# A change to a kernel

A Trainium2 kernel in Tile. Each change is traced through the code before it is run; then its result is given, and at the end why.

## The inputs

From the reference program:

~~~python
D_MODEL = 2048
BATCH = 1
SEQ = 256
DEPTH = 1
GRID_W = 64
CTX_LEN = 256
EPS = 1e-6
ATT_HEADS = 16
ATT_KV_HEADS = 4
ATT_GROUP = ATT_HEADS // ATT_KV_HEADS
ATT_HEAD_DIM = 128
ATT_WIDTH = ATT_HEADS * ATT_HEAD_DIM
ATT_KV_WIDTH = ATT_KV_HEADS * ATT_HEAD_DIM
WINDOW = 128
Q_BLOCK = 128
ROPE_BASE = 10000.0
HG_HEADS = 16
HG_EXPAND = 128
HG_HEAD_V = 128
HG_FDIM = HG_HEADS * HG_EXPAND
HG_VDIM = HG_HEADS * HG_HEAD_V
CHUNK = 64
LB_REST_INIT = 1.5
N_BRANCH = 2
OFF_ATT_Q = 0
OFF_ATT_K = OFF_ATT_Q + ATT_WIDTH
OFF_ATT_V = OFF_ATT_K + ATT_KV_WIDTH
OFF_ATT_G = OFF_ATT_V + ATT_KV_WIDTH
OFF_HG_Q = OFF_ATT_G + ATT_WIDTH
OFF_HG_FF = OFF_HG_Q + HG_FDIM
OFF_HG_FB = OFF_HG_FF + HG_FDIM
OFF_HG_I = OFF_HG_FB + HG_FDIM
OFF_HG_G = OFF_HG_I + HG_VDIM
OFF_MERGE = OFF_HG_G + HG_VDIM
IN_COLS = OFF_MERGE + N_BRANCH * D_MODEL
kernel_name = 'hybrid_hgrn2_swa_sink_block'
_drawn_inputs = setup_inputs
def setup_inputs(seed: int = 0) -> dict:
    key = jax.random.key(seed)
    ks = jax.random.split(key, 17)
    f32 = jnp.float32
    nrm = lambda k, shape: jax.random.normal(k, shape, dtype=f32)
    return {
        'x': nrm(ks[0], (BATCH, SEQ, D_MODEL)),
        'c': nrm(ks[1], (BATCH, D_MODEL)),
        'ctx': nrm(ks[2], (BATCH, CTX_LEN, D_MODEL)),
        'c_ctx': nrm(ks[3], (D_MODEL,)),
        'w_ada': nrm(ks[4], (DEPTH, D_MODEL, 3 * D_MODEL)) * (0.5 * D_MODEL ** -0.5),
        'b_ada': nrm(ks[5], (DEPTH, 3 * D_MODEL)) * 0.02,
        'norm_gain': 1.0 + 0.02 * nrm(ks[6], (DEPTH, D_MODEL)),
        'w_in': nrm(ks[7], (DEPTH, D_MODEL, IN_COLS)) * D_MODEL ** -0.5,
        'b_merge': nrm(ks[8], (DEPTH, N_BRANCH, D_MODEL)) * 0.02,
        'lb_logits_fwd': (0.1 * nrm(ks[9], (DEPTH + 1, HG_FDIM))).at[-1].add(LB_REST_INIT),
        'lb_logits_bwd': (0.1 * nrm(ks[10], (DEPTH + 1, HG_FDIM))).at[-1].add(LB_REST_INIT),
        'hgrn_norm_gain': 1.0 + 0.02 * nrm(ks[11], (DEPTH, HG_VDIM)),
        'w_o_hgrn': nrm(ks[12], (DEPTH, HG_VDIM, D_MODEL)) * HG_VDIM ** -0.5,
        'sink_logits': nrm(ks[13], (DEPTH, ATT_HEADS)) * 0.5,
        'w_o_attn': nrm(ks[14], (DEPTH, ATT_WIDTH, D_MODEL)) * ATT_WIDTH ** -0.5,
        'w_out': nrm(ks[15], (DEPTH, D_MODEL, D_MODEL)) * D_MODEL ** -0.5,
        'final_norm_gain': 1.0 + 0.02 * nrm(ks[16], (D_MODEL,)),
    }
def setup_inputs(seed=0):
    import zlib
    import numpy as np
    out = dict(_drawn_inputs(seed))
    spreads = {}
    factors = {'ctx': 6.502,
     'c_ctx': 3.121,
     'b_ada': 5.965,
     'norm_gain': 8.0,
     'b_merge': 21.596,
     'lb_logits_fwd': 2.936,
     'lb_logits_bwd': 2.984,
     'hgrn_norm_gain': 39.943,
     'sink_logits': 8.0,
     'final_norm_gain': 8.418}
    for name, (base, spread) in spreads.items():
        noise = np.random.default_rng([zlib.crc32(name.encode()), seed]).standard_normal(out[name].shape)
        drawn = base * np.exp(spread * noise) if base else spread * noise
        out[name] = jnp.asarray(drawn.astype(out[name].dtype))
    for name, factor in factors.items():
        out[name] = (out[name] * factor).astype(out[name].dtype)
    return out
~~~

## The kernel

This version passes the check below. Parts that the changes do not touch are left out, as marked.

~~~python
from contextlib import ExitStack
import concourse.bass as bass
import concourse.tile as tile
from concourse import mybir
from concourse._compat import with_exitstack
F32 = mybir.dt.float32
F32R = mybir.dt.float32r
U8 = mybir.dt.uint8
AF = mybir.ActivationFunctionType
ALU = mybir.AluOpType
PSUM = bass.MemoryType.PSUM
P = 128
D = 2048
T = 256
KT = D // P
HD = 128
EPS = 1e-6
NEG = -3.0e38
PRIO = 100000
C_Q, C_K, C_V, C_G = 0, 2048, 2560, 3072
C_HQ, C_FF, C_FB, C_HI, C_HG = 5120, 7168, 9216, 11264, 13312
C_MA, C_MB = 15360, 17408
K_ID = 0
K_COS = 128
K_SIN = K_COS + 2 * HD
K_TRI = K_SIN + 2 * HD
K_END = K_TRI + 2 * P
LEVELS = (1, 2, 4, 8, 16, 32, 64)
@with_exitstack
def block_kernel(ctx: ExitStack, tc: tile.TileContext, x, c, cx, c_ctx, w_ada, b_ada, norm_gain, w_in,
# ... lines 31 to 33 left out
    def pl(name, bufs=1, **kw):
        return tc.tile_pool(name=name, bufs=bufs, **kw)
    base = ctx.enter_context(pl("base"))
    wp = ctx.enter_context(pl("wp"))
    pj = ctx.enter_context(pl("pj", 4, space=PSUM))
    ps = ctx.enter_context(pl("ps", 1, space=PSUM))
    def row_bcast(src, n):
        return bass.AP(src.tensor, src.offset, [[0, P], [1, n]])
    def wload(w, row0, nk, col0, ncol, rp=None):
        raw = (rp or wp).tile([P, 1024], F32, tag="raw", name="raw", bufs=4)
        rv = raw[:, : len(col0) * nk * ncol].rearrange("p (g k c) -> p g k c", g=len(col0), k=nk)
        for g, co in enumerate(col0):
            nc.sync.dma_start(rv[:, g], w[row0: row0 + nk * P, co: co + ncol].rearrange("(k p) c -> p k c", p=P))
        return raw, rv
    def wchunk(w, row0, nk, col0, ncol):
        cl = col0 if isinstance(col0, tuple) else (col0,)
        raw, rv = wload(w, row0, nk, cl, ncol)
        h = wp.tile([P, 1024], F32R, tag="wh", name="wh", bufs=3)
        lo = wp.tile([P, 1024], F32R, tag="wl", name="wl", bufs=3)
        n = len(cl) * nk * ncol
        with tc.high_priority(PRIO):
            act.activation(h[:, :n], raw[:, :n], AF.Copy)
            dve.tensor_tensor(lo[:, :n], raw[:, :n], h[:, :n].bitcast(F32), op=ALU.subtract)
        parts = [(h[:, g * nk * ncol: (g + 1) * nk * ncol].rearrange("p (k c) -> p k c", k=nk),
                  lo[:, g * nk * ncol: (g + 1) * nk * ncol].rearrange("p (k c) -> p k c", k=nk)) for g in range(len(cl))]
        return parts if isinstance(col0, tuple) else parts[0]
    def mm3(o, s, m, first, last):
        pe.matmul(o, s[0], m[0], start=first, stop=False)
        pe.matmul(o, s[0], m[1], start=False, stop=False)
        pe.matmul(o, s[1], m[0], start=False, stop=last)
    def bank(name="pj"):
        return pj.tile([P, 512], F32, tag="pj", name=name)
    def proj_tok(w, col0, src, toks, also=None):
        banks = [bank() for _ in toks]
        for k0 in range(0, KT, 2):
            h, lo = wchunk(w, k0 * P, 2, col0, 512)
            for i, t in enumerate(toks):
                for j in range(2):
                    mm3(banks[i], src(k0 + j, t), (h[:, j, :], lo[:, j, :]), k0 + j == 0, k0 + j == KT - 1)
            if also:
                also(k0)
        return banks
    def proj_col_chunk(banks, ch, k0, ntok, nk=4, j0=0):
        h, lo = ch
        for i in range(2):
            cs = slice(i * P, (i + 1) * P)
            for j in range(j0, j0 + nk):
                kt = k0 + j
                mm3(banks[i][:, :ntok], (h[:, j, cs], lo[:, j, cs]), (xH[:, kt, :ntok], xL[:, kt, :ntok]),
                    kt == 0, kt == KT - 1)
    def proj_col(w, col0, ntok):
        banks = [bank() for _ in range(2)]
        for k0 in range(0, KT, 4):
            proj_col_chunk(banks, wchunk(w, k0 * P, 4, col0, 256), k0, ntok)
        return banks
    cs = base.tile([P, K_END], F32, name="cs")
    ident = cs[:, K_ID: K_ID + P]
    mk = base.tile([P, 8, P], U8, name="mk")
    mhalf = base.tile([P, 8], F32, name="mhalf")
    pool.memset(mhalf, -0.5)
    ones = base.tile([P, P], F32, name="ones")
    pool.memset(ones, 1.0)
    zeros = base.tile([P, T], F32, name="zeros")
    pool.memset(zeros, 0.0)
    xH = base.tile([P, KT, 512], F32R, tag="xH", name="xH")
    xL = base.tile([P, KT, 512], F32R, tag="xL", name="xL")
    bH = base.tile([P, KT, T], F32R, name="bH")
    bL = base.tile([P, KT, T], F32R, name="bL")
    cols = base.tile([P, P], F32, name="cols")
    lbc = base.tile([P, 4, 16], F32, name="lbc")
    turn = [0]
    def alt():
        turn[0] ^= 1
        return f"al{turn[0] + 1}"
    def rstd_of(ss, n, rs):
        w = ss.shape[1]
        pool.tensor_scalar(rs, ss, 1.0 / n, EPS, op0=ALU.mult, op1=ALU.add)
        pool.tensor_tensor(rs, rs, mhalf[:, :w], op=ALU.pow)
    def x_st(kt, t):
        sl = slice(t * P, (t + 1) * P)
        return xH[:, kt, sl], xL[:, kt, sl]
    def ada_unit(u, rp, cT):
        pa = ps.tile([P, 512], F32, tag="al1", name="pa")
        for k0 in range(0, KT, 4):
# ... lines 118 to 121 left out
        part = rp.tile([P, 256], F32, tag="part", name="part", bufs=2)
        act.activation(part, pa[:, :256], AF.Copy)
        tq = ps.tile([P, 512], F32, tag="tp", name="tq")
        for q in range(2):
            pe.transpose(tq[:, q * P: (q + 1) * P], part[:, q * P: (q + 1) * P], ident)
        red = rp.tile([P, 2, 2], F32, tag="red", name="red", bufs=2)
        dve.tensor_reduce(red, tq[:, :256].rearrange("p (q g r) -> p q r g", q=2, g=4)[:, :, 0:2, :],
                          mybir.AxisListType.X, ALU.add)
        return red
    def gate_chunk(acc, g, k0):
        wr = wload(w_ada, k0 * P, 2, (4096 + 512 * g,), 512)[1][:, 0]
        for j in range(2):
            cc = cg[:, k0 + j: k0 + j + 1]
            if k0 + j == 0:
                dve.tensor_scalar(acc, wr[:, j, :], cc, None, op0=ALU.mult)
            else:
                dve.scalar_tensor_tensor(acc, wr[:, j, :], cc, acc, op0=ALU.mult, op1=ALU.add)
    def gate_end(acc, g):
        tq = ps.tile([P, 512], F32, tag="tp", name="tqg")
        for q in range(4):
            pe.transpose(tq[:, q * P: (q + 1) * P], acc[:, q * P: (q + 1) * P], ident)
        red = base.tile([P, 4], F32, tag="redg", name="redg")
        dve.tensor_reduce(red, tq.rearrange("p (q k) -> p q k", q=4), mybir.AxisListType.X, ALU.add)
        gv = gcol[:, 4 * g: 4 * g + 4]
        dve.tensor_tensor(gv, red, gv, op=ALU.add)
    cg = base.tile([P, KT], F32, name="cg")
    gcol = base.tile([P, KT], F32, name="gcol")
    with pl("st", reuse_waits="tile") as st:
        cT = st.tile([P, KT, 32], F32, name="cT")
        rows = st.tile([P, P], F32, name="rows")
        crow = st.tile([48, P], F32, name="crow")
        rv = lambda a: a.rearrange("(r p) -> r p", p=P)
        with tc.high_priority(3 * PRIO):
# ... lines 155 to 158 left out
            csig = st.tile([32, P], F32, name="csig")
            act.activation(csig, crow[:32], AF.Sigmoid)
            dve.tensor_tensor(crow[:32], csig, crow[:32], op=ALU.mult)
            tp = ps.tile([P, 512], F32, tag="tp", name="tp")
# ... lines 163 to 167 left out
        xr = [st.tile([P, D], F32, tag=f"xr{i}", name=f"xr{i}") for i in range(4)]
# ... lines 169 to 174 left out
        tp = ps.tile([P, 512], F32, tag="tp", name="tp")
        pe.transpose(tp[:, :P], rows, ident)
        dve.tensor_copy(cols, tp[:, :P])
        ssx = st.tile([P, 4], F32, name="ssx")
        ssy = st.tile([P, 4, 4], F32, name="ssy")
        rsx = st.tile([P, 4], F32, name="rsx")
        def load_x():
            for i in range(4):
                with tc.high_priority(2 * PRIO):
                    nc.sync.dma_start(xr[i], (x if i < 2 else cx)[(i % 2) * P: (i % 2 + 1) * P, :])
        def scale_x():
            for i in range(4):
                for n in range(4):
                    sq = base.tile([P, 512], F32, tag="sm", name="sq", bufs=2)
                    act.activation(sq, xr[i][:, n * 512: (n + 1) * 512], AF.Square, accum_out=ssy[:, i, n: n + 1])
                dve.tensor_reduce(ssx[:, i: i + 1], ssy[:, i, :], mybir.AxisListType.X, ALU.add)
                rstd_of(ssx[:, i: i + 1], D, rsx[:, i: i + 1])
                dve.tensor_scalar(xr[i], xr[i], rsx[:, i: i + 1], None, op0=ALU.mult)
        mod = st.tile([P, 2, KT, 2], F32, name="mod")
        def modulation(u, s):
            with tc.high_priority(2 * PRIO):
                modulation_(u, s)
        def modulation_(u, s):
            red = ada_unit(8 * s + u, st, cT)
            bcol = cols[:, 16 * s + 2 * u: 16 * s + 2 * u + 2].unsqueeze(2).to_broadcast([P, 2, 2])
            mv = mod[:, s, 2 * u: 2 * u + 2, :]
            dve.tensor_tensor(mv, red, bcol, op=ALU.add)
            if s == 1:
                dve.tensor_scalar(mv, mv, 1.0, None, op0=ALU.add)
                ngc = cols[:, 32 + 2 * u: 34 + 2 * u].unsqueeze(2).to_broadcast([P, 2, 2])
                dve.tensor_tensor(mv, mv, ngc, op=ALU.mult)
        def bounds():
            l4 = cols[:, 48:112].rearrange("p (d r h) -> p d r h", d=2, r=2)
            lm = st.tile([P, 2, 16], F32, name="lm")
            le = st.tile([P, 2, 2, 16], F32, name="le")
# ... lines 210 to 217 left out
            mkf = wp.tile([P, 1024], F32, tag="raw", name="mkf", bufs=4)
# ... lines 219 to 224 left out
        first = [(bank(), bank()), (bank(), bank()),
                 tuple(ps.tile([P, 512], F32, tag=tg, name="pf") for tg in ("o", "al2"))]
        for u in range(8):
# ... lines 228 to 235 left out
            for kt in range(2 * u, 2 * u + 2):
                tk = ps.tile([P, 512], F32, tag="tp", name="tk")
                for i in range(4):
                    pe.transpose(tk[:, i * P: (i + 1) * P], xr[i][:, kt * P: (kt + 1) * P], ident)
                xm = base.tile([P, 512], F32, tag="sm", name="xm", bufs=2)
                for i in range(2):
                    ts_ = slice(i * T, (i + 1) * T)
                    dve.tensor_scalar(xm[:, ts_], tk[:, ts_], mod[:, 1, kt, i: i + 1], mod[:, 0, kt, i: i + 1],
                                      op0=ALU.mult, op1=ALU.add)
                act.activation(xH[:, kt, :], xm, AF.Copy)
                dve.tensor_tensor(xL[:, kt, :], xm, xH[:, kt, :].bitcast(F32), op=ALU.subtract)
            proj_col_chunk(first[0], ch[0], 2 * u, 512, 2)
            proj_col_chunk(first[1], ch[1], 2 * u, 512, 2)
            proj_col_chunk(first[2], ch2, 4 * (u // 2), 512, 2, 2 * (u % 2))
    with pl("hg", reuse_waits="tile") as hp:
        def forget(banks, d, h0, F):
            for i in range(2):
                sg = base.tile([P, 512], F32, tag="sm", name="sg", bufs=2)
                act.activation(sg, banks[i], AF.Sigmoid)
                dve.tensor_scalar(F[:, i, :], sg, lbc[:, 2 + d, h0 + i: h0 + i + 1],
                                  lbc[:, d, h0 + i: h0 + i + 1], op0=ALU.mult, op1=ALU.add)
        def pair(g, p, v, vc, gate, F, banks_q):
            h0 = 4 * g + 2 * p
            hs = slice(2 * p * HD, (2 * p + 2) * HD)
            A = hp.tile([P, 4, 512], F32, tag="A", name="A")
            E = hp.tile([P, 2, 2, T], F32, tag="AT", name="E")
            qT = hp.tile([P, 512], F32, tag="qT", name="qT")
            ksum = hp.tile([P, 512], F32, tag="ksum", name="ksum")
            def v3(ap):
                return ap.rearrange("p (h t) -> p h t", h=2)
            for d in range(2):
                act.activation(v3(A[:, 3 * d, :]), F[d][:, :, 0:T], AF.Identity, scale=-1.0, bias=1.0)
# ... lines 268 to 277 left out
            wT = hp.tile([P, 8, P], F32, tag="TT", name="wT")
            for d in range(2):
                tw = ps.tile([P, 512], F32, tag="tp", name="tw")
# ... lines 281 to 284 left out
            S = hp.tile([P, 2, 2, HD], F32, tag="S", name="S")
            sb = ps.tile([P, 512], F32, tag=alt(), name="sb")
# ... lines 287 to 293 left out
            for i in range(2):
                sg = base.tile([P, 512], F32, tag="sm", name="sgq", bufs=2)
# ... lines 296 to 300 left out
            AT = hp.tile([P, 8, P], F32, tag="AT", name="AT")
            dg = ps.tile([P, 512], F32, tag=alt(), name="dg")
# ... lines 303 to 306 left out
            TT = hp.tile([P, 1024], F32, tag="TT", name="TT")
# ... lines 308 to 310 left out
            def mix(a0, da, t0, nt, b):
                return bass.AP(Af.tensor, Af.offset + a0 * 512 + t0,
                               [pst, [2 * b, nt // (2 * b)], [da * 512 + b, 2], [1, b]])
            b = 1
            while b <= 128:
                al = ps.tile([P, 512], F32, tag=alt(), name="al")
                if b < 128:
                    Km = hp.tile([P, 512], F32, tag="Km", name="Km", bufs=2)
# ... lines 319 to 361 left out
            ob = ps.tile([P, 2, 2, HD], F32, tag="o", name="ob")
# ... lines 363 to 372 left out
            ss = hp.tile([P, 4], F32, tag="ss", name="ss", bufs=2)
            rs = hp.tile([P, 4], F32, tag="rs", name="rs", bufs=2)
            ot = hp.tile([P, 2, 2, HD], F32, tag="ot", name="ot")
# ... lines 376 to 384 left out
            to = ps.tile([P, 2, 2, HD], F32, tag="tp", name="to")
# ... lines 386 to 394 left out
        for g in range(4):
            for p in range(2):
                h0 = 4 * g + 2 * p
                F = [None if h0 == 2 and d == 0 else
                     hp.tile([P, 2, 512], F32, tag=f"F{d}", name=f"F{d}", bufs=2 - d) for d in range(2)]
                if g == 0 and p == 0:
                    F1 = hp.tile([P, 2, 512], F32, tag="F0", name="F1", bufs=2)
# ... lines 402 to 410 left out
                if p == 0:
                    acc = hp.tile([P, 512], F32, tag="acc", name="acc")
                    bv = proj_tok(w_in, C_HI + 512 * g, x_st, range(4), lambda k0: gate_chunk(acc, g, k0))
                    v = hp.tile([P, 2, 512], F32, tag="v", name="v")
                    vc = hp.tile([P, 2, 512], F32, tag="vc", name="vc")
                    for t in range(4):
                        act.activation((v if t < 2 else vc)[:, t % 2, :], bv[t], AF.Copy)
                    gate_end(acc, g)
                    bg = proj_tok(w_in, C_HG + 512 * g, x_st, range(2))
                    gate = hp.tile([P, 2, 512], F32, tag="gate", name="gate")
                    for t in range(2):
                        sg = base.tile([P, 512], F32, tag="sm", name="sgg", bufs=2)
                        act.activation(sg, bg[t], AF.Sigmoid)
                        dve.tensor_tensor(gate[:, t, :], bg[t], sg, op=ALU.mult)
                banks_q = proj_col(w_in, C_HQ + h0 * HD, T)
                pair(g, p, v, vc, gate, F, banks_q)
    def b_st(kt, t):
        sl = slice(t * P, (t + 1) * P)
        return bH[:, kt, sl], bL[:, kt, sl]
    mg = ctx.enter_context(pl("mg", reuse_waits="tile"))
    y = mg.tile([P, 2, D], F32, name="y")
    def merge_gate(col0, n, row):
        bm = proj_tok(w_in, col0 + n * 512, x_st, range(2))
        bb = base.tile([P, 512], F32, tag="bb", name="bb", bufs=2)
        nc.scalar.dma_start(bb, row_bcast(b_merge[row: row + 1, n * 512: (n + 1) * 512], 512))
        res = []
        for t in range(2):
            sg = base.tile([P, 512], F32, tag="sm", name="sm", bufs=2)
            dve.tensor_tensor(sg, bm[t], bb, op=ALU.add)
            act.activation(sg, sg, AF.Sigmoid)
            res.append(sg)
        return res
    for n in range(4):
        sg = merge_gate(C_MA, n, 0)
        by = proj_tok(w_oh, n * 512, b_st, range(2))
        for t in range(2):
            dve.tensor_tensor(y[:, t, n * 512: (n + 1) * 512], by[t], sg[t], op=ALU.mult)
    with pl("at", reuse_waits="tile") as at:
        kT = at.tile([P, 4, 512], F32, name="kT")
        va = at.tile([P, 4, 512], F32, name="va")
        sk = at.tile([P, 16], F32, name="sk")
        nc.scalar.dma_start(sk, row_bcast(sink, 16))
        def rope(dst, src, t):
            cos = cs[:, K_COS + t * HD: K_COS + (t + 1) * HD].unsqueeze(1).to_broadcast([P, 4, HD])
            dve.tensor_tensor(dst, src.rearrange("p (h d) -> p h d", h=4), cos, op=ALU.mult)
            tmp = base.tile([P, 4, 2, 2, 32], F32, tag="bb", name="rt", bufs=2)
            sv = src.rearrange("p (h a s d) -> p h a s d", h=4, a=2, s=2)
            sn = cs[:, K_SIN + t * HD: K_SIN + (t + 1) * HD].rearrange("p (a s d) -> p a s d", a=2, s=2)
            for s in range(2):
                dve.tensor_tensor(tmp[:, :, :, s, :], sv[:, :, :, 1 - s, :],
                                  sn[:, :, s, :].unsqueeze(1).to_broadcast([P, 4, 2, 32]), op=ALU.mult)
            tf = tmp.rearrange("p h a s d -> p h (a s d)")
            dve.tensor_tensor(dst, dst, tf, op=ALU.add)
        bk = proj_tok(w_in, C_K, x_st, range(4))
        for t in range(4):
            kr = at.tile([P, 4, HD], F32, tag="qr", name="kr", bufs=2)
            if t < 2:
                rope(kr, bk[t], t)
            else:
                act.activation(kr, bk[t].rearrange("p (h d) -> p h d", h=4), AF.Copy)
            tk = ps.tile([P, 512], F32, tag="tp", name="tkk")
            for j in range(4):
                pe.transpose(tk[:, j * P: (j + 1) * P], kr[:, j, :], ident)
            act.activation(kT[:, :, t * P: (t + 1) * P], tk.rearrange("p (j t) -> p j t", j=4), AF.Copy)
        bv = proj_tok(w_in, C_V, x_st, range(4))
        for t in range(4):
            act.activation(va[:, t, :], bv[t], AF.Copy)
        for j in range(4):
            bq = proj_tok(w_in, C_Q + 512 * j, x_st, range(2))
            qT = at.tile([P, 2, 4, P], F32, tag="qT", name="qTa", bufs=2)
            for t in range(2):
                qr = at.tile([P, 4, HD], F32, tag="qr", name="qr", bufs=2)
                rope(qr, bq[t], t)
                tk = ps.tile([P, 512], F32, tag="tp", name="tkq")
                for i in range(4):
                    pe.transpose(tk[:, i * P: (i + 1) * P], qr[:, i, :], ident)
                act.activation(qT[:, t, :, :].rearrange("p h t -> p (h t)"), tk, AF.Copy, scale=HD ** -0.5)
            bg = proj_tok(w_in, C_G + 512 * j, x_st, range(2))
            ga = at.tile([P, 2, 512], F32, tag="ga", name="ga")
            for t in range(2):
                sg = base.tile([P, 512], F32, tag="sm", name="sga", bufs=2)
                act.activation(sg, bg[t], AF.Sigmoid)
                dve.tensor_tensor(ga[:, t, :], bg[t], sg, op=ALU.mult)
            for t in range(2):
                ob = ps.tile([P, 4, HD], F32, tag="o", name="oba")
                mx = at.tile([P, 4, 4], F32, tag="mx", name="mx", bufs=2)
                tri = cs[:, K_TRI + t * P: K_TRI + (t + 1) * P]
                for i in range(4):
                    h = 4 * j + i
                    s_ = ps.tile([P, 512], F32, tag=alt(), name="s")
                    pe.matmul(s_, qT[:, t, i, :], kT[:, j, :], start=True, stop=True)
                    mt = s_[:, (1 - t) * P: (2 - t) * P]
                    dve.tensor_tensor(mt, mt, tri, op=ALU.add)
                    dve.tensor_reduce(mx[:, 0, i: i + 1], s_, mybir.AxisListType.X, ALU.max)
                    dve.tensor_scalar(mx[:, 1, i: i + 1], mx[:, 0, i: i + 1], sk[:, h: h + 1], -1.0,
                                      op0=ALU.max, op1=ALU.mult)
                    pr = base.tile([P, 512], F32, tag="sm", name="pr", bufs=2)
                    act.activation(pr, s_, AF.Exp, bias=mx[:, 1, i: i + 1], accum_out=mx[:, 2, i: i + 1])
                    tk = ps.tile([P, 512], F32, tag="tp", name="tkp")
                    for q in range(4):
                        pe.transpose(tk[:, q * P: (q + 1) * P], pr[:, q * P: (q + 1) * P], ident)
                    pT = at.tile([P, 4, P], F32, tag="pT", name="pT", bufs=2)
                    dve.tensor_copy(pT.rearrange("p a b -> p (a b)"), tk)
                    for q in range(4):
                        pe.matmul(ob[:, i, :], pT[:, q, :], va[:, q, j * HD: (j + 1) * HD], start=q == 0, stop=q == 3)
                dve.tensor_tensor(mx[:, 3, :], mx[:, 1, :], sk[:, 4 * j: 4 * j + 4], op=ALU.add)
                act.activation(mx[:, 3, :], mx[:, 3, :], AF.Exp)
                dve.tensor_tensor(mx[:, 2, :], mx[:, 2, :], mx[:, 3, :], op=ALU.add)
                dve.reciprocal(mx[:, 2, :], mx[:, 2, :])
                br = base.tile([P, 4, HD], F32, tag="bb", name="br", bufs=2)
                for i in range(4):
                    dve.scalar_tensor_tensor(br[:, i, :], ob[:, i, :], mx[:, 2, i: i + 1],
                                             ga[:, t, i * HD: (i + 1) * HD], op0=ALU.mult, op1=ALU.mult)
                tk = ps.tile([P, 4, HD], F32, tag="tp", name="tkb")
                for i in range(4):
                    pe.transpose(tk[:, i, :], br[:, i, :], ident)
                ht = bH[:, 4 * j: 4 * j + 4, t * P: (t + 1) * P]
                act.activation(ht, tk, AF.Copy)
                dve.tensor_tensor(bL[:, 4 * j: 4 * j + 4, t * P: (t + 1) * P], tk, ht.bitcast(F32), op=ALU.subtract)
    fp = ctx.enter_context(pl("fp", reuse_waits="tile"))
    yH = fp.tile([P, KT, T], F32R, name="yH")
    yL = fp.tile([P, KT, T], F32R, name="yL")
    for n in range(4):
        sg = merge_gate(C_MB, n, 1)
        by = proj_tok(w_oa, n * 512, b_st, range(2))
        for t in range(2):
            yt = fp.tile([P, 512], F32, tag="yt", name="yt", bufs=2)
            dve.tensor_tensor(yt, by[t], sg[t], op=ALU.mult)
            yv = y[:, t, n * 512: (n + 1) * 512]
            dve.tensor_tensor(yv, yv, yt, op=ALU.add)
            tk = ps.tile([P, 4, P], F32, tag="tp", name="tky")
            for i in range(4):
                pe.transpose(tk[:, i, :], y[:, t, (4 * n + i) * P: (4 * n + i + 1) * P], ident)
            hv = yH[:, 4 * n: 4 * n + 4, t * P: (t + 1) * P]
            act.activation(hv, tk, AF.Copy)
            dve.tensor_tensor(yL[:, 4 * n: 4 * n + 4, t * P: (t + 1) * P], tk, hv.bitcast(F32), op=ALU.subtract)
    def y_st(kt, t):
        sl = slice(t * P, (t + 1) * P)
        return yH[:, kt, sl], yL[:, kt, sl]
    x1 = base.tile([P, 6144], F32, tag="xH", name="x1")
    xv = x1[:, :4096].rearrange("p (t d) -> p t d", t=2)
    gt = x1[:, 4096:6144]
    fg = base.tile([P, D], F32, tag="xL", name="fg")
    nc.scalar.dma_start(fg, row_bcast(fin_gain, D))
    nc.scalar.dma_start(xv, x.rearrange("(t p) d -> p t d", p=P))
    for n in range(4):
        pg = ps.tile([P, 512], F32, tag="o", name="pg")
        dg = base.tile([P, 4, P], F32, tag="bb", name="dgm", bufs=2)
        for q in range(4):
            dve.tensor_scalar(dg[:, q, :], ident, gcol[:, 4 * n + q: 4 * n + q + 1], None, op0=ALU.mult)
        pe.matmul(pg, ones, dg.rearrange("p q c -> p (q c)"), start=True, stop=True)
        act.activation(gt[:, n * 512: (n + 1) * 512], pg, AF.Copy)
    ssf = fp.tile([P, 2, 4], F32, name="ssf")
    for n in range(4):
        ns = slice(n * 512, (n + 1) * 512)
        bo = proj_tok(w_out, n * 512, y_st, range(2))
        for t in range(2):
            ht = fp.tile([P, 512], F32, tag="yt", name="ht", bufs=2)
            dve.tensor_tensor(ht, bo[t], gt[:, ns], op=ALU.mult)
            dve.tensor_tensor(xv[:, t, ns], xv[:, t, ns], ht, op=ALU.add)
            sq = base.tile([P, 512], F32, tag="sm", name="fsq", bufs=2)
            act.activation(sq, xv[:, t, ns], AF.Square, accum_out=ssf[:, t, n: n + 1])
    rsf = fp.tile([P, 2], F32, name="rsf")
    for t in range(2):
        tot = fp.tile([P, 1], F32, tag="tot", name="tot", bufs=2)
        dve.tensor_reduce(tot, ssf[:, t, :], mybir.AxisListType.X, ALU.add)
        rstd_of(tot, D, rsf[:, t: t + 1])
        for n in range(4):
            ns = slice(n * 512, (n + 1) * 512)
            dve.scalar_tensor_tensor(xv[:, t, ns], xv[:, t, ns], rsf[:, t: t + 1], fg[:, ns], op0=ALU.mult, op1=ALU.mult)
        nc.sync.dma_start(out[t * P: (t + 1) * P, :], xv[:, t, :])
def _constants():
    import numpy as np
    cst = np.zeros((P, K_END), np.float32)
    cst[:, K_ID: K_ID + P] = np.eye(P, dtype=np.float32)
    tok = np.arange(T)
    row, col = (tok // 64).astype(np.float32), (tok % 64).astype(np.float32)
    inv = (1.0 / (np.float32(10000.0) ** (np.arange(0, 64, 2, dtype=np.float32) / np.float32(64)))).astype(np.float32)
    ar, ac = row[:, None] * inv[None], col[:, None] * inv[None]
    ang = np.concatenate([ar, ar, ac, ac], axis=-1).astype(np.float32)
    sign = np.repeat(np.array([-1, 1, -1, 1], np.float32), 32)
    cos, sin = np.cos(ang), np.sin(ang) * sign
    for t in range(2):
        cst[:, K_COS + t * HD: K_COS + (t + 1) * HD] = cos[t * P: (t + 1) * P]
        cst[:, K_SIN + t * HD: K_SIN + (t + 1) * HD] = sin[t * P: (t + 1) * P]
    i, j = np.arange(P)[:, None], np.arange(P)[None, :]
    cst[:, K_TRI: K_TRI + P] = np.where(i >= j, 0.0, NEG)
    cst[:, K_TRI + P: K_TRI + 2 * P] = np.where(j >= i, 0.0, NEG)
    msk = np.zeros((P, 8, P), np.float32)
    for n, b in enumerate(LEVELS):
        msk[:, n] = (i // (2 * b) == j // (2 * b)) & (i // b != j // b)
    return cst, msk.reshape(P, 8 * P)
def kernel(**inputs):
# ... lines 604 to 618 left out
    for name, v in ins.items():
        v = np.ascontiguousarray(v)
        arrays[f"in_{name}_dram"] = v
        args.append(nc.dram_tensor(f"in_{name}_dram", v.shape, mybir.dt.from_np(v.dtype), kind="ExternalInput").ap())
    args.append(nc.dram_tensor("out_0_dram", (T, D), F32, kind="ExternalOutput").ap())
# ... lines 624 to 628 left out
~~~

## The check

Each version is built for the chip and then run in the instruction-level simulator with its race detector on. The run must end, and the outputs must be finite and agree with the reference within bounds. A version can fail by a data race, a semaphore race, a deadlock, NaN or inf, wrong values, a read of memory that it has not written, or a refusal by the build. The simulator fills memory that was never written with NaN and refuses most reads of bytes that still belong to an earlier tile. Tile gives a tile its slot at its first write; tiles of one tag take their slots in the order in which the code first writes them, while other ready work may be reordered; a deadlock over slots is found when the kernel is built. The race detector takes semaphore waits and drains, with what follows from them, as order. Queue order serves between TensorE's matmuls and transposes, except in the row-tile case below; on another engine it does not order a compute instruction's write after an earlier compute instruction's read, whatever the distance. It also counts as data races, when nothing orders them, two engines on one PSUM bank and 32-partition quadrant, reads included; two matmuls from different row tiles of one tiling mode into one bank and quadrant; and two Pool instructions in which different Q7 cores both read or both write the same 16 partitions, the cores being counted from each operand's start partition. A wait on an engine's compute instruction covers its earlier compute instructions. Most reads of SBUF or PSUM bytes last written under another tensor's name are refused, padding included.

## Change 1, to the kernel above

~~~diff
--- before.py
+++ after.py
@@ -63,7 +63,7 @@
         pe.matmul(o, s[1], m[0], start=False, stop=last)
     def bank(name="pj"):
         return pj.tile([P, 512], F32, tag="pj", name=name)
-    def proj_tok(w, col0, src, toks, also=None):
+    def proj_tok_g(w, col0, src, toks, also=None):
         banks = [bank() for _ in toks]
         for k0 in range(0, KT, 2):
             h, lo = wchunk(w, k0 * P, 2, col0, 512)
@@ -72,7 +72,15 @@
                     mm3(banks[i], src(k0 + j, t), (h[:, j, :], lo[:, j, :]), k0 + j == 0, k0 + j == KT - 1)
             if also:
                 also(k0)
+            yield
         return banks
+    def proj_tok(*a):
+        g = proj_tok_g(*a)
+        while True:
+            try:
+                next(g)
+            except StopIteration as e:
+                return e.value
     def proj_col_chunk(banks, ch, k0, ntok, nk=4, j0=0):
         h, lo = ch
         for i in range(2):
@@ -428,28 +436,36 @@
         sl = slice(t * P, (t + 1) * P)
         return bH[:, kt, sl], bL[:, kt, sl]
     mg = ctx.enter_context(pl("mg", reuse_waits="tile"))
-    y = mg.tile([P, 2, D], F32, name="y")
-    def merge_gate(col0, n, row):
-        bm = proj_tok(w_in, col0 + n * 512, x_st, range(2))
+    y = [mg.tile([P, 2, 512], F32, name=f"y{n}") for n in range(4)]
+    def merge_gate(bm, n, row, dst):
         bb = base.tile([P, 512], F32, tag="bb", name="bb", bufs=2)
-        nc.scalar.dma_start(bb, row_bcast(b_merge[row: row + 1, n * 512: (n + 1) * 512], 512))
-        res = []
+        nc.sync.dma_start(bb, row_bcast(b_merge[row: row + 1, n * 512: (n + 1) * 512], 512))
         for t in range(2):
-            sg = base.tile([P, 512], F32, tag="sm", name="sm", bufs=2)
-            dve.tensor_tensor(sg, bm[t], bb, op=ALU.add)
-            act.activation(sg, sg, AF.Sigmoid)
-            res.append(sg)
-        return res
-    for n in range(4):
-        sg = merge_gate(C_MA, n, 0)
+            dve.tensor_tensor(dst[:, t, :], bm[t], bb, op=ALU.add)
+            act.activation(dst[:, t, :], dst[:, t, :], AF.Sigmoid)
+    def part_a(n):
         by = proj_tok(w_oh, n * 512, b_st, range(2))
         for t in range(2):
-            dve.tensor_tensor(y[:, t, n * 512: (n + 1) * 512], by[t], sg[t], op=ALU.mult)
-    with pl("at", reuse_waits="tile") as at:
-        kT = at.tile([P, 4, 512], F32, name="kT")
-        va = at.tile([P, 4, 512], F32, name="va")
+            dve.tensor_tensor(y[n][:, t, :], by[t], y[n][:, t, :], op=ALU.mult)
+    for n in range(4):
+        merge_gate(proj_tok(w_in, C_MA + n * 512, x_st, range(2)), n, 0, y[n])
+        if n == 2:
+            part_a(0)
+    for n in range(1, 4):
+        part_a(n)
+    XH, XL = xH[:, :, T:], xL[:, :, T:]
+    def k_mov(j):
+        return XH[:, 2 * j: 2 * j + 2, :], XL[:, 2 * j: 2 * j + 2, :]
+    def v_st(kt, j):
+        r, co = 8 + 2 * kt + j // 2, (j % 2) * HD
+        return XH[:, r, co: co + HD], XL[:, r, co: co + HD]
+    def split(dh, dl, src, **kw):
+        act.activation(dh, src, AF.Copy, **kw)
+        dve.tensor_tensor(dl, src, dh.bitcast(F32), op=ALU.subtract)
+    sgb = {}
+    with pl("at", reuse_waits="tile") as at, tc.manual_schedule(engines={mybir.EngineType.PE}):
         sk = at.tile([P, 16], F32, name="sk")
-        nc.scalar.dma_start(sk, row_bcast(sink, 16))
+        nc.sync.dma_start(sk, row_bcast(sink, 16))
         def rope(dst, src, t):
             cos = cs[:, K_COS + t * HD: K_COS + (t + 1) * HD].unsqueeze(1).to_broadcast([P, 4, HD])
             dve.tensor_tensor(dst, src.rearrange("p (h d) -> p h d", h=4), cos, op=ALU.mult)
@@ -462,97 +478,146 @@
             tf = tmp.rearrange("p h a s d -> p h (a s d)")
             dve.tensor_tensor(dst, dst, tf, op=ALU.add)
         bk = proj_tok(w_in, C_K, x_st, range(4))
+        kr = at.tile([P, 4, 4, HD], F32, tag="pTH", name="kr")
         for t in range(4):
-            kr = at.tile([P, 4, HD], F32, tag="qr", name="kr", bufs=2)
             if t < 2:
-                rope(kr, bk[t], t)
+                rope(kr[:, t], bk[t], t)
             else:
-                act.activation(kr, bk[t].rearrange("p (h d) -> p h d", h=4), AF.Copy)
-            tk = ps.tile([P, 512], F32, tag="tp", name="tkk")
-            for j in range(4):
-                pe.transpose(tk[:, j * P: (j + 1) * P], kr[:, j, :], ident)
-            act.activation(kT[:, :, t * P: (t + 1) * P], tk.rearrange("p (j t) -> p j t", j=4), AF.Copy)
+                act.activation(kr[:, t], bk[t].rearrange("p (h d) -> p h d", h=4), AF.Copy)
         bv = proj_tok(w_in, C_V, x_st, range(4))
         for t in range(4):
-            act.activation(va[:, t, :], bv[t], AF.Copy)
+            rows = slice(8 + 2 * t, 10 + 2 * t)
+            split(XH[:, rows, :], XL[:, rows, :], bv[t].rearrange("p (r c) -> p r c", r=2))
+        def keys():
+            for t in range(4):
+                tk = ps.tile([P, 512], F32, tag="tp", name="tkk")
+                for j in range(4):
+                    pe.transpose(tk[:, j * P: (j + 1) * P], kr[:, t, j, :], ident)
+                dst = [X[:, t // 2: 8: 2, (t % 2) * P: (t % 2 + 1) * P] for X in (XH, XL)]
+                split(dst[0], dst[1], tk.rearrange("p (j t) -> p j t", j=4))
+                yield
+        def group_in(j, st):
+            bq = yield from proj_tok_g(w_in, C_Q + 512 * j, x_st, range(2))
+            qr = []
+            for t in range(2):
+                qr.append(base.tile([P, 4, HD], F32, tag="sm", name="qr", bufs=2))
+                rope(qr[t], bq[t], t)
+            st["q"] = [at.tile([P, 2, 4, P], F32R, tag=tg, name=tg, bufs=2) for tg in ("qTH", "qTL")]
+            st["g"] = at.tile([P, 4, T], F32, tag="ga", name="ga")
+            for hf in range(2):
+                bg = [bank() for _ in range(2)]
+                for k0 in range(0, KT, 4):
+                    proj_col_chunk(bg, wchunk(w_in, k0 * P, 4, C_G + 512 * j + 256 * hf, 256), k0, T)
+                    yield
+                    if hf == 0 and k0 in (0, 8):
+                        t = k0 // 8
+                        tk = ps.tile([P, 512], F32, tag="tp", name="tkq")
+                        for i in range(4):
+                            pe.transpose(tk[:, i * P: (i + 1) * P], qr[t][:, i, :], ident)
+                        qh, ql = [X[:, t].rearrange("p h t -> p (h t)") for X in st["q"]]
+                        act.activation(qh, tk, AF.Copy, scale=HD ** -0.5)
+                        dve.scalar_tensor_tensor(ql, tk, HD ** -0.5, qh.bitcast(F32), op0=ALU.mult, op1=ALU.subtract)
+                for i in range(2):
+                    sg = base.tile([P, 512], F32, tag="bb", name="sga", bufs=2)
+                    act.activation(sg[:, :T], bg[i][:, :T], AF.Sigmoid)
+                    dve.tensor_tensor(st["g"][:, 2 * hf + i, :], bg[i][:, :T], sg[:, :T], op=ALU.mult)
+        def attend(j, st):
+            kH, kL = k_mov(j)
+            prs = {}
+            pT = None
+            for s_ in range(9):
+                if s_ < 8:
+                    t, i = s_ // 4, s_ % 4
+                    h = 4 * j + i
+                    sc = ps.tile([P, 512], F32, tag=alt(), name="sc")
+                    q = [X[:, t, i, :] for X in st["q"]]
+                    mm3(sc.rearrange("p (a k) -> p a k", a=2), q, (kH, kL), True, True)
+                    mt = sc[:, (1 - t) * P: (2 - t) * P]
+                    tri = cs[:, K_TRI + t * P: K_TRI + (t + 1) * P]
+                    mx = at.tile([P, 4], F32, tag="mx", name="mx", bufs=4)
+                    dve.tensor_tensor(mt, mt, tri, op=ALU.add)
+                    dve.tensor_reduce(mx[:, 0:1], sc, mybir.AxisListType.X, ALU.max)
+                    dve.tensor_scalar(mx[:, 1:2], mx[:, 0:1], sk[:, h: h + 1], -1.0, op0=ALU.max, op1=ALU.mult)
+                    pr = base.tile([P, 512], F32, tag="sm", name="pr", bufs=2)
+                    act.activation(pr, sc, AF.Exp, bias=mx[:, 1:2], accum_out=mx[:, 2:3])
+                    act.activation(mx[:, 3:4], sk[:, h: h + 1], AF.Exp, bias=mx[:, 1:2])
+                    dve.tensor_tensor(mx[:, 2:3], mx[:, 2:3], mx[:, 3:4], op=ALU.add)
+                    dve.reciprocal(mx[:, 2:3], mx[:, 2:3])
+                    dve.tensor_scalar(pr, pr, mx[:, 2:3], None, op0=ALU.mult)
+                    prs[s_] = pr
+                yield
+                if s_ >= 1:
+                    t, i = (s_ - 1) // 4, (s_ - 1) % 4
+                    if i == 0:
+                        pT = [at.tile([P, 4, 4, P], F32R, tag=tg, name=tg) for tg in ("pTH", "pTL")]
+                    tk = ps.tile([P, 4, P], F32, tag="tp", name="tkp")
+                    for q in range(4):
+                        pe.transpose(tk[:, q, :], prs[s_ - 1][:, q * P: (q + 1) * P], ident)
+                    split(pT[0][:, :, i, :], pT[1][:, :, i, :], tk)
+                    yield
+                    if i == 3:
+                        ob = ps.tile([P, 512], F32, tag="o", name="oba")
+                        for kt in range(4):
+                            mm3(ob, v_st(kt, j), [X[:, kt].rearrange("p h t -> p (h t)") for X in pT], kt == 0, kt == 3)
+                        br = base.tile([P, 4, P], F32, tag="bb", name="br", bufs=2)
+                        dve.tensor_tensor(br, ob.rearrange("p (h t) -> p h t", h=4), st["g"][:, :, t * P: (t + 1) * P],
+                                          op=ALU.mult)
+                        hs = slice(4 * j, 4 * j + 4)
+                        split(bH[:, hs, t * P: (t + 1) * P], bL[:, hs, t * P: (t + 1) * P], br)
+        def run(g):
+            for _ in g:
+                pass
+        def weave(g, filler, n):
+            for _ in g:
+                for _ in range(n):
+                    next(filler, None)
+            run(filler)
+        def gates_b(n):
+            sgb[n] = yield from proj_tok_g(w_in, C_MB + n * 512, x_st, range(2))
+        st = {}
+        weave(keys(), group_in(0, st), 2)
         for j in range(4):
-            bq = proj_tok(w_in, C_Q + 512 * j, x_st, range(2))
-            qT = at.tile([P, 2, 4, P], F32, tag="qT", name="qTa", bufs=2)
-            for t in range(2):
-                qr = at.tile([P, 4, HD], F32, tag="qr", name="qr", bufs=2)
-                rope(qr, bq[t], t)
-                tk = ps.tile([P, 512], F32, tag="tp", name="tkq")
-                for i in range(4):
-                    pe.transpose(tk[:, i * P: (i + 1) * P], qr[:, i, :], ident)
-                act.activation(qT[:, t, :, :].rearrange("p h t -> p (h t)"), tk, AF.Copy, scale=HD ** -0.5)
-            bg = proj_tok(w_in, C_G + 512 * j, x_st, range(2))
-            ga = at.tile([P, 2, 512], F32, tag="ga", name="ga")
-            for t in range(2):
-                sg = base.tile([P, 512], F32, tag="sm", name="sga", bufs=2)
-                act.activation(sg, bg[t], AF.Sigmoid)
-                dve.tensor_tensor(ga[:, t, :], bg[t], sg, op=ALU.mult)
-            for t in range(2):
-                ob = ps.tile([P, 4, HD], F32, tag="o", name="oba")
-                mx = at.tile([P, 4, 4], F32, tag="mx", name="mx", bufs=2)
-                tri = cs[:, K_TRI + t * P: K_TRI + (t + 1) * P]
-                for i in range(4):
-                    h = 4 * j + i
-                    s_ = ps.tile([P, 512], F32, tag=alt(), name="s")
-                    pe.matmul(s_, qT[:, t, i, :], kT[:, j, :], start=True, stop=True)
-                    mt = s_[:, (1 - t) * P: (2 - t) * P]
-                    dve.tensor_tensor(mt, mt, tri, op=ALU.add)
-                    dve.tensor_reduce(mx[:, 0, i: i + 1], s_, mybir.AxisListType.X, ALU.max)
-                    dve.tensor_scalar(mx[:, 1, i: i + 1], mx[:, 0, i: i + 1], sk[:, h: h + 1], -1.0,
-                                      op0=ALU.max, op1=ALU.mult)
-                    pr = base.tile([P, 512], F32, tag="sm", name="pr", bufs=2)
-                    act.activation(pr, s_, AF.Exp, bias=mx[:, 1, i: i + 1], accum_out=mx[:, 2, i: i + 1])
-                    tk = ps.tile([P, 512], F32, tag="tp", name="tkp")
-                    for q in range(4):
-                        pe.transpose(tk[:, q * P: (q + 1) * P], pr[:, q * P: (q + 1) * P], ident)
-                    pT = at.tile([P, 4, P], F32, tag="pT", name="pT", bufs=2)
-                    dve.tensor_copy(pT.rearrange("p a b -> p (a b)"), tk)
-                    for q in range(4):
-                        pe.matmul(ob[:, i, :], pT[:, q, :], va[:, q, j * HD: (j + 1) * HD], start=q == 0, stop=q == 3)
-                dve.tensor_tensor(mx[:, 3, :], mx[:, 1, :], sk[:, 4 * j: 4 * j + 4], op=ALU.add)
-                act.activation(mx[:, 3, :], mx[:, 3, :], AF.Exp)
-                dve.tensor_tensor(mx[:, 2, :], mx[:, 2, :], mx[:, 3, :], op=ALU.add)
-                dve.reciprocal(mx[:, 2, :], mx[:, 2, :])
-                br = base.tile([P, 4, HD], F32, tag="bb", name="br", bufs=2)
-                for i in range(4):
-                    dve.scalar_tensor_tensor(br[:, i, :], ob[:, i, :], mx[:, 2, i: i + 1],
-                                             ga[:, t, i * HD: (i + 1) * HD], op0=ALU.mult, op1=ALU.mult)
-                tk = ps.tile([P, 4, HD], F32, tag="tp", name="tkb")
-                for i in range(4):
-                    pe.transpose(tk[:, i, :], br[:, i, :], ident)
-                ht = bH[:, 4 * j: 4 * j + 4, t * P: (t + 1) * P]
-                act.activation(ht, tk, AF.Copy)
-                dve.tensor_tensor(bL[:, 4 * j: 4 * j + 4, t * P: (t + 1) * P], tk, ht.bitcast(F32), op=ALU.subtract)
+            nxt = {}
+            if j < 3:
+                weave(attend(j, st), group_in(j + 1, nxt), 1)
+            else:
+                def fill():
+                    yield from gates_b(0)
+                    sg0 = mg.tile([P, 2, 512], F32, tag="sgb", name="sgb")
+                    merge_gate(sgb[0], 0, 1, sg0)
+                    sgb[0] = sg0
+                    yield from gates_b(1)
+                weave(attend(j, st), fill(), 1)
+            st = nxt
     fp = ctx.enter_context(pl("fp", reuse_waits="tile"))
-    yH = fp.tile([P, KT, T], F32R, name="yH")
-    yL = fp.tile([P, KT, T], F32R, name="yL")
-    for n in range(4):
-        sg = merge_gate(C_MB, n, 1)
+    xv = [fp.tile([P, D], F32, name=f"xv{t}") for t in range(2)]
+    fg = fp.tile([P, D], F32, name="fg")
+    gt = fp.tile([P, D], F32, name="gt")
+    for t in range(2):
+        nc.sync.dma_start(xv[t], x[t * P: (t + 1) * P, :])
+    nc.sync.dma_start(fg, row_bcast(fin_gain, D))
+    def part_b(n):
         by = proj_tok(w_oa, n * 512, b_st, range(2))
         for t in range(2):
-            yt = fp.tile([P, 512], F32, tag="yt", name="yt", bufs=2)
-            dve.tensor_tensor(yt, by[t], sg[t], op=ALU.mult)
-            yv = y[:, t, n * 512: (n + 1) * 512]
-            dve.tensor_tensor(yv, yv, yt, op=ALU.add)
+            yt = base.tile([P, 512], F32, tag="sm", name="yt", bufs=2)
+            dve.tensor_tensor(yt, by[t], sgb[n][:, t, :], op=ALU.mult)
+            dve.tensor_tensor(y[n][:, t, :], y[n][:, t, :], yt, op=ALU.add)
             tk = ps.tile([P, 4, P], F32, tag="tp", name="tky")
             for i in range(4):
-                pe.transpose(tk[:, i, :], y[:, t, (4 * n + i) * P: (4 * n + i + 1) * P], ident)
-            hv = yH[:, 4 * n: 4 * n + 4, t * P: (t + 1) * P]
-            act.activation(hv, tk, AF.Copy)
-            dve.tensor_tensor(yL[:, 4 * n: 4 * n + 4, t * P: (t + 1) * P], tk, hv.bitcast(F32), op=ALU.subtract)
+                pe.transpose(tk[:, i, :], y[n][:, t, i * P: (i + 1) * P], ident)
+            ks = slice(4 * n, 4 * n + 4)
+            split(XH[:, ks, t * P: (t + 1) * P], XL[:, ks, t * P: (t + 1) * P], tk)
+    for n in range(4):
+        part_b(n)
+        if n < 3:
+            sgn = mg.tile([P, 2, 512], F32, tag="sgb", name="sgb")
+            merge_gate(sgb[n + 1], n + 1, 1, sgn)
+            sgb[n + 1] = sgn
+        if n < 2:
+            sgb[n + 2] = proj_tok(w_in, C_MB + (n + 2) * 512, x_st, range(2))
     def y_st(kt, t):
         sl = slice(t * P, (t + 1) * P)
-        return yH[:, kt, sl], yL[:, kt, sl]
-    x1 = base.tile([P, 6144], F32, tag="xH", name="x1")
-    xv = x1[:, :4096].rearrange("p (t d) -> p t d", t=2)
-    gt = x1[:, 4096:6144]
-    fg = base.tile([P, D], F32, tag="xL", name="fg")
-    nc.scalar.dma_start(fg, row_bcast(fin_gain, D))
-    nc.scalar.dma_start(xv, x.rearrange("(t p) d -> p t d", p=P))
+        return XH[:, kt, sl], XL[:, kt, sl]
     for n in range(4):
         pg = ps.tile([P, 512], F32, tag="o", name="pg")
         dg = base.tile([P, 4, P], F32, tag="bb", name="dgm", bufs=2)
@@ -565,20 +630,24 @@
         ns = slice(n * 512, (n + 1) * 512)
         bo = proj_tok(w_out, n * 512, y_st, range(2))
         for t in range(2):
-            ht = fp.tile([P, 512], F32, tag="yt", name="ht", bufs=2)
+            ht = base.tile([P, 512], F32, tag="bb", name="ht", bufs=2)
             dve.tensor_tensor(ht, bo[t], gt[:, ns], op=ALU.mult)
-            dve.tensor_tensor(xv[:, t, ns], xv[:, t, ns], ht, op=ALU.add)
+            dve.tensor_tensor(xv[t][:, ns], xv[t][:, ns], ht, op=ALU.add)
             sq = base.tile([P, 512], F32, tag="sm", name="fsq", bufs=2)
-            act.activation(sq, xv[:, t, ns], AF.Square, accum_out=ssf[:, t, n: n + 1])
+            act.activation(sq, xv[t][:, ns], AF.Square, accum_out=ssf[:, t, n: n + 1])
+            dve.tensor_tensor(xv[t][:, ns], xv[t][:, ns], fg[:, ns], op=ALU.mult)
     rsf = fp.tile([P, 2], F32, name="rsf")
     for t in range(2):
         tot = fp.tile([P, 1], F32, tag="tot", name="tot", bufs=2)
         dve.tensor_reduce(tot, ssf[:, t, :], mybir.AxisListType.X, ALU.add)
         rstd_of(tot, D, rsf[:, t: t + 1])
-        for n in range(4):
-            ns = slice(n * 512, (n + 1) * 512)
-            dve.scalar_tensor_tensor(xv[:, t, ns], xv[:, t, ns], rsf[:, t: t + 1], fg[:, ns], op0=ALU.mult, op1=ALU.mult)
-        nc.sync.dma_start(out[t * P: (t + 1) * P, :], xv[:, t, :])
+        for n in range(2):
+            ns = slice(n * 1024, (n + 1) * 1024)
+            if n == 0:
+                dve.tensor_scalar(xv[t][:, ns], xv[t][:, ns], rsf[:, t: t + 1], None, op0=ALU.mult)
+            else:
+                act.activation(xv[t][:, ns], xv[t][:, ns], AF.Copy, scale=rsf[:, t: t + 1])
+            (nc.sync if n == 0 else nc.scalar).dma_start(out[t * P: (t + 1) * P, ns], xv[t][:, ns])
 def _constants():
     import numpy as np
     cst = np.zeros((P, K_END), np.float32)
~~~

### Trace

1. The diff, hunk by hunk.
   - `proj_tok` becomes a generator `proj_tok_g` (a yield per weight chunk) plus a driver; banks are tag `pj`, 4 slots.
   - `y` splits into four `[P,2,512]` tiles. `merge_gate` writes its destination in place and uses `bb` (2 slots), and part A is reordered.
   - `XH`, `XL` are columns 256..511 of `xH`, `xL`; K goes to rows 0..7 and V to rows 8..15.
   - The `at` block gains `manual_schedule` on PE, `kr` on tag `pTH`, and generators `keys`, `group_in`, `attend`. Tags are `sm` (2), `bb` (2), `qTH`/`qTL` (2), `ga`, `pTH`/`pTL` (1 each), `mx` (4), and in PSUM `tp`, `o`, `al1`, `al2` (1 each).
   - `weave` interleaves `attend(j)` with `group_in(j+1)`, and for the last j with gate projections.
   - Part B writes y's split into `XH`/`XL`. `xv`, `fg`, `gt` become `fp` tiles, and the final scale and store are cut in halves.

2. `proj_tok` driver: `next(g)` until `StopIteration`, returning `e.value`, which is `banks`. For K, 8 chunks of two k tiles give kt 0..15, `start` at 0 and `stop` at 15. The count is unchanged.

3. Are the K and V overlays indexed consistently? `keys` at t writes rows `t//2: 8: 2`, so j lands in row 2j + t//2, columns (t%2)·128. For j=3, t=3 that is row 7, columns 128..255. `k_mov(3)` reads rows 6..7, all 256 columns, which is token order 0..511. V at t writes rows 8+2t, 9+2t; `v_st(kt,j)` reads row 8+2kt+j//2, column (j%2)·128. For kt=3, j=3 that is row 15, column 128. Every byte read has a writer.

4. Do those writes destroy context tokens still needed? K and V are the last projections over `range(4)`. The V split is written after all C_V matmuls in program order, so Tile records the write-after-read. Later uses are `range(2)` or `ntok=T`, columns 0..255 only. Disjoint.

5. Attention arithmetic: `sc` is `[P,512]`, its view `[P,2,256]` matching the moving operand. `mm3(..., True, True)` gives start on the first matmul and stop on the third. `pr` is normalised by `mx[:,2:3]` after the sink exponent is added. `ob` is `[d, (h t)]`, and `st["g"]` is channel-major from `proj_col_chunk`, head 2·hf+i. Layouts agree with `bH[:, hs, ...]`. On operands, each split reads one PSUM tile and one SBUF tile on VectorE, within the one-PSUM-input limit that the Trainium skill's PSUM page gives.

6. The interleaving with numbers, `weave(attend(0), group_in(1), 1)`. `attend` yields once at s_=0, then twice for each s_ of 1..8: 17 yields.
   - #1 is s_=0; #8 and #9 are s_=4; #12 and #13 are s_=6; #16 and #17 are s_=8.
   - `group_in` yields 8 times in `proj_tok_g`, 4 in hf=0 and 4 in hf=1: 16 yields.
   - At #9 it makes `qr[0]`, `qr[1]` and the first gate chunk; at #12 the last hf=0 chunk.
   - At #13 it leaves the hf=0 chunk loop and writes the `sga` tiles and `st["g"]`. At #17 it does the same for hf=1.
   - After #17 `attend` resumes at `if i == 3` for t=1, emitting `ob`, then `br`.

7. Can `sm` jam? First-write order there is pr0..pr4, qr0, qr1, pr5, pr6, pr7. The PE order is: pr3 transposed before #9, qr0 transposed at #10, pr4 transposed before #11, qr1 transposed at #12, pr5 transposed before #13. So qr0 takes pr3's slot, and qr1 and pr5 take the slots of qr0 and pr4, before any PE instruction needs them. Score matmuls use `al1`/`al2` only, whose banks free after the exponent. No cycle here.

8. Can `pj` jam? bq(1) takes two banks, released by the ropes. bg for hf=0 takes two, and hf=1 fits in the other two even if the hf=0 banks stay held. PE can therefore reach `ob` for t=1.

9. Now `ga`: `st["g"] = at.tile([P, 4, T], F32, tag="ga", name="ga")`. No `bufs` is given, and `pl("at", ...)` defaults to `bufs=1`, so there is one slot.
   - The group 0 tile is written in the first weave.
   - Its last reader is `dve.tensor_tensor(br, ob..., st["g"][:, :, t * P: ...])` for t=1, emitted after #17.
   - Group 1's tile is first written at #13, by `dve.tensor_tensor(st["g"][:, 2 * hf + i, :], bg[i][:, :T], sg[:, :T], op=ALU.mult)`, with `st` being `nxt`.
   - That write must wait for the slot, hence for `br` of t=1, which comes later in the code.

10. Could the scheduler run `br` of t=1 ahead of it? VectorE is not under the manual schedule, and by step 8 `ob` can be computed, so the question turns on `br`'s own slot. It is `tag="bb"`, `bufs=2`. The order of first writes in `bb` from #13 is: sga(hf0,i0), sga(hf0,i1), sga(hf1,i0), sga(hf1,i1), br(t=1).
    - sga(hf0,i0) and sga(hf0,i1) each get a slot for their Sigmoid.
    - Each is released only after its multiply into the new `ga` tile.
    - That multiply waits for the `ga` slot, which waits for br(t=1), which waits in `bb` behind sga(hf1,i0), which has no free slot.

    The cycle closes: new `ga` → old `ga` release → `br` → `bb` → `sga` → new `ga`. Nothing is left to reorder, since first writes within a tag keep code order.

11. Does the first group escape? `group_in(0)` runs with no earlier `ga`, so it passes. The cycle is met at j=0 → 1, in the first attend weave. `qTH`/`qTL` have two slots and are not part of it.

12. Remaining places. `sgb` with one slot: `part_b(n)` reads the old tile before `merge_gate` writes the next, so it is ordered. `pTH` is held by `kr` until the key transposes, which precede the first `pT` write. `part_b` overwrites K and V rows after their last reads. In the tail, each half of `xv[t]` is scaled before its store.

13. Weighing: the layouts and the aliasing of context columns close. The one-slot `ga` tile, combined with the two-slot `bb`, gives a cycle that no schedule avoids. Omitted lines (`pair`, `ada_unit`, `bounds`, `kernel`) do not enter it. The forecast is a slot deadlock found when the kernel is built.

Verdict before the run: it deadlocks (chance of passing: 5 in 100).

### Result

The version deadlocked.

~~~text
DeadlockException: Deadlock detected!
Tile ga_9631 (needed by I-9831, InstTensorTensor from kernel.py::523) is waiting for a slot of tag 'ga' (without tag= or offset=, a tile's tag is its name) of pool 'at' (bufs=1); all of that tag's slots are held by ga_9100.
Tile sga_9985 (needed by I-9986, InstActivation from kernel.py::522) is waiting for a slot of tag 'bb' of pool 'base' (bufs=2); all of that tag's slots are held by sga_9829, sga_9832.
Tile wh_10117 (needed by I-10119, InstActivation from kernel.py::55) is waiting for a slot of tag 'wh' (without tag= or offset=, a tile's tag is its name) of pool 'wp' (bufs=3); all of that tag's slots are held by wh_10026, wh_10058, wh_10085.
Tile raw_10229 (needed by I-10230, InstDMACopy from kernel.py::46) is waiting for a slot of tag 'raw' (without tag= or offset=, a tile's tag is its name) of pool 'wp' (bufs=4); all of that tag's slots are held by raw_10115, raw_10140, raw_10172, raw_10197.
Tile pj_10022 (needed by I-10030, InstMatmult from kernel.py::61) is waiting for a slot of tag 'pj' (without tag= or offset=, a tile's tag is its name) of pool 'pj' (bufs=4); all of that tag's slots are held by pj_9632, pj_9633, pj_9835, pj_9836.
If the tiles on a line above must be live at the same time, raise bufs= for their tag or give some of them another tag.
  line 693, in kernel: with tile.TileContext(nc, schedule_with_timeline_sim=True) as tc:
~~~

## Trying a fix

Steps 9 and 10 found this: ga_9631 waits for ga_9100, sga_9829 and sga_9832 hold both `bb` slots, and sga_9985 waits in front of `br`; the wh, raw and pj lines follow. Consecutive groups need separate gate slots. `sgb`, idle until j=3, supplies one without the 4 KiB of `bufs=2`.

~~~diff
--- before.py
+++ after.py
@@ -504,5 +504,5 @@
                 rope(qr[t], bq[t], t)
             st["q"] = [at.tile([P, 2, 4, P], F32R, tag=tg, name=tg, bufs=2) for tg in ("qTH", "qTL")]
-            st["g"] = at.tile([P, 4, T], F32, tag="ga", name="ga")
+            st["g"] = (at if j % 2 else mg).tile([P, 4, T], F32, tag="ga" if j % 2 else "sgb", name="ga")
             for hf in range(2):
                 bg = [bank() for _ in range(2)]
~~~

Groups 0 and 2 take `sgb`, groups 1 and 3 take `ga`. Each new gate tile then waits only for a group two back, so the `sga` multiplies free `bb` for `br`. `sg0` waits for group 2, which attend(2) has finished reading. Both slots hold 4096 bytes per partition, so the space total stays; the printed tiles sum to about 212,100 bytes of about 212,800. A tight fit and faults that the deadlock hid are the remaining risks. Chance of passing: 77 in 100.

The patched version passed the check.

The run confirms that the tiles fit and that the check finds no fault behind the deadlock; the patched version was not run on a chip. The try's sentence that consecutive groups need separate gate slots is too strong: the cycle also passes through the tag `bb`, which `sga` and `br` share, so a separate tag for `br` would open this cycle as well. That was not run, and a further slot takes space. The patch cures the fault for the check: neighbouring groups hold different gate slots, and the interleaving stays. It gives up the independence of `sgb`, since `sg0` now waits for the last read of group 2's gate. No other printed line needs the same mend.

## Why change 1 failed

The deciding rule is the check's own: first writes within a tag keep code order, so a tile can wait behind an earlier one of its tag however ready its operands are. A slot returns only after all accesses of the tile that holds it. Before the change one gate slot was enough, because each group read its gate fully for both values of `t` before the next group's code wrote one.

On a chip. The build stops while the instructions are being ordered, so no program exists and nothing reaches a chip.

The trace in hindsight. Steps 9 and 10 decided it, and the message confirms both tags. Recounting gives 17 yields in `attend` and 16 in `group_in`, with the gate write after yield 13, as stated.

Step 8 stands: pj_9632, pj_9633, pj_9835 and pj_9836 are the hf=0 and hf=1 banks of `group_in(1)`, which fill the four slots as it counted. The waiting pj_10022 is the next bank that the code takes, in `group_in(2)`, so it comes after `ob` for t=1.

One detail is false. Step 5 says that each split reads one PSUM tile and one SBUF tile on VectorE, but the split of `br` into `bH` and `bL` reads two SBUF tiles. The limit of one PSUM input is still kept, so the forecast is not affected.

The space total matters to the choice of repair, and the trace did not take it. The forecast of the try did, and the patched version fitted.

To carry over. When generators interleave one group's consumer with the next group's producer, look for each tag with one slot where the next group's first write comes in the code before the last read of the previous group's tile. A second slot removes that wait. With one slot the late reader must be able to run first, so follow its operands and its own output tag to see whether the early writer's temporaries fill that tag.
